# A change to a kernel

A Trainium2 kernel in Tile. Each change is traced through the code before it is run; then its result is given, and at the end why.

## The reference

~~~python
import jax, jax.numpy as jnp
from jax import lax
import numpy as np
D_MODEL = 1024
BATCH = 1
SEQ = 256
DEPTH = 2
CHUNK = 64
N_META = 16
CONV_WIDTH = 31
POOL_WINDOWS = (2, 4, 8, 16)
N_POOL_GROUPS = len(POOL_WINDOWS)
POOL_GROUP = D_MODEL // N_POOL_GROUPS
D_FF = 2816
N_EXPERTS = 8
TOP_K = 2
D_FF_EXPERT = 3584
N_MIX_A = (DEPTH + 1) // 2
N_MIX_B = DEPTH // 2
N_DENSE = (DEPTH + 1) // 2
N_MOE = DEPTH // 2
RMS_EPS = 1e-6
LN_EPS = 1e-5
kernel_name = "hybrid_conv_pool_moe_encoder"
def rms_norm(x, g):
    xf = x.astype(jnp.float32)
    y = xf * lax.rsqrt(jnp.mean(xf * xf, axis=-1, keepdims=True) + RMS_EPS)
    return y.astype(x.dtype) * g
def layer_norm(x, g, b):
    xf = x.astype(jnp.float32)
    mu = jnp.mean(xf, axis=-1, keepdims=True)
    var = jnp.mean(jnp.square(xf - mu), axis=-1, keepdims=True)
    y = (xf - mu) * lax.rsqrt(var + LN_EPS)
    return y.astype(x.dtype) * g + b
def conformer_conv(h, w_pw1, b_pw1, w_dw, b_dw, ln_g, ln_b, w_pw2, b_pw2):
    u = h @ w_pw1 + b_pw1
    a, gate = jnp.split(u, 2, axis=-1)
    u = a * jax.nn.sigmoid(gate)
    u = lax.conv_general_dilated(
        u, w_dw[:, None, :].astype(u.dtype),
        window_strides=(1,), padding=((CONV_WIDTH - 1, 0),),
        dimension_numbers=("NWC", "WIO", "NWC"),
        feature_group_count=D_MODEL) + b_dw
    u = jax.nn.silu(layer_norm(u, ln_g, ln_b))
    return u @ w_pw2 + b_pw2
def multiscale_pool(h, w_group, scale):
    B, L, _ = h.shape
    hg = h.reshape(B, L, N_POOL_GROUPS, POOL_GROUP).astype(jnp.float32)
    pos = jnp.arange(L)
    outs = []
    for gi, w in enumerate(POOL_WINDOWS):
        xg = hg[:, :, gi, :]
        cs = jnp.cumsum(xg, axis=1)
        cs_shift = jnp.pad(cs, ((0, 0), (w, 0), (0, 0)))[:, :L]
        count = jnp.minimum(pos + 1, w).astype(jnp.float32)[None, :, None]
        outs.append((cs - cs_shift) / count - xg)
    pooled = jnp.stack(outs, axis=2).astype(h.dtype)
    mixed = jnp.einsum("blgc,gcd->blgd", pooled, w_group)
    return mixed.reshape(B, L, D_MODEL) * scale
def swiglu(h, w_gate, w_up, w_down):
    return (jax.nn.silu(h @ w_gate) * (h @ w_up)) @ w_down
def moe_swiglu(h, w_router, e_gate, e_up, e_down):
    logits = (h @ w_router).astype(jnp.float32)
    top_vals, top_idx = lax.top_k(logits, TOP_K)
    top_w = jax.nn.softmax(top_vals, axis=-1)
    combine = jnp.sum(jax.nn.one_hot(top_idx, N_EXPERTS, dtype=jnp.float32)
                      * top_w[..., None], axis=-2).astype(h.dtype)
    y = jnp.zeros_like(h)
    for e in range(N_EXPERTS):
        y = y + combine[..., e:e + 1] * swiglu(h, e_gate[e], e_up[e], e_down[e])
    return y
def setup_inputs(seed: int = 0) -> dict:
    key = jax.random.key(seed)
    ks = iter(jax.random.split(key, 32))
    D = D_MODEL
    def nrm(shape, fan_in):
        return jax.random.normal(next(ks), shape, jnp.float32) * (fan_in ** -0.5)
    def gain(shape):
        return 1.0 + 0.05 * jax.random.normal(next(ks), shape, jnp.float32)
    def bias(shape):
        return 0.02 * jax.random.normal(next(ks), shape, jnp.float32)
    return {
        "x": jax.random.normal(next(ks), (BATCH, SEQ, D), jnp.float32),
        "meta_tokens": jax.random.normal(next(ks), (N_META, D), jnp.float32),
        "conv_w_pw1": nrm((N_MIX_A, D, 2 * D), D),
        "conv_b_pw1": bias((N_MIX_A, 2 * D)),
        "conv_w_dw": nrm((N_MIX_A, CONV_WIDTH, D), CONV_WIDTH),
        "conv_b_dw": bias((N_MIX_A, D)),
        "conv_ln_g": gain((N_MIX_A, D)),
        "conv_ln_b": bias((N_MIX_A, D)),
        "conv_w_pw2": nrm((N_MIX_A, D, D), D),
        "conv_b_pw2": bias((N_MIX_A, D)),
        "pool_w_group": nrm((N_MIX_B, N_POOL_GROUPS, POOL_GROUP, POOL_GROUP), POOL_GROUP),
        "pool_scale": gain((N_MIX_B, D)),
        "ffn_w_gate": nrm((N_DENSE, D, D_FF), D),
        "ffn_w_up": nrm((N_DENSE, D, D_FF), D),
        "ffn_w_down": nrm((N_DENSE, D_FF, D), D_FF),
        "moe_w_router": nrm((N_MOE, D, N_EXPERTS), D),
        "moe_w_gate": nrm((N_MOE, N_EXPERTS, D, D_FF_EXPERT), D),
        "moe_w_up": nrm((N_MOE, N_EXPERTS, D, D_FF_EXPERT), D),
        "moe_w_down": nrm((N_MOE, N_EXPERTS, D_FF_EXPERT, D), D_FF_EXPERT),
        "mix_norm_g": gain((DEPTH, D)),
        "ffn_norm_g": gain((DEPTH, D)),
        "final_norm_g": gain((D,)),
    }
def reference(x, meta_tokens,
              conv_w_pw1, conv_b_pw1, conv_w_dw, conv_b_dw, conv_ln_g, conv_ln_b,
              conv_w_pw2, conv_b_pw2,
              pool_w_group, pool_scale,
              ffn_w_gate, ffn_w_up, ffn_w_down,
              moe_w_router, moe_w_gate, moe_w_up, moe_w_down,
              mix_norm_g, ffn_norm_g, final_norm_g):
    B = x.shape[0]
    meta = jnp.broadcast_to(meta_tokens[None].astype(x.dtype), (B, N_META, D_MODEL))
    h = jnp.concatenate([meta, x], axis=1)
    for i in range(DEPTH):
        j = i // 2
        hn = rms_norm(h, mix_norm_g[i])
        if i % 2 == 0:
            h = h + conformer_conv(hn, conv_w_pw1[j], conv_b_pw1[j], conv_w_dw[j],
                                   conv_b_dw[j], conv_ln_g[j], conv_ln_b[j],
                                   conv_w_pw2[j], conv_b_pw2[j])
        else:
            h = h + multiscale_pool(hn, pool_w_group[j], pool_scale[j])
        hn = rms_norm(h, ffn_norm_g[i])
        if i % 2 == 0:
            h = h + swiglu(hn, ffn_w_gate[j], ffn_w_up[j], ffn_w_down[j])
        else:
            h = h + moe_swiglu(hn, moe_w_router[j], moe_w_gate[j], moe_w_up[j], moe_w_down[j])
    h = h[:, N_META:]
    return rms_norm(h, final_norm_g)
_drawn_inputs = setup_inputs
def setup_inputs(seed=0):
    import zlib
    import numpy as np
    out = dict(_drawn_inputs(seed))
    spreads = {}
    factors = {'conv_ln_b': 3.159}
    for name, (base, spread) in spreads.items():
        noise = np.random.default_rng([zlib.crc32(name.encode()), seed]).standard_normal(out[name].shape)
        drawn = base * np.exp(spread * noise) if base else spread * noise
        out[name] = __import__('jax').numpy.asarray(drawn.astype(out[name].dtype))
    for name, factor in factors.items():
        out[name] = (out[name] * factor).astype(out[name].dtype)
    return out
~~~

## The kernel

This version passes the check below. Parts that the changes do not touch are left out, as marked.

~~~python
import numpy as np
import concourse.bass as bass
import concourse.tile as tile
from concourse import mybir
F32 = mybir.dt.float32
F32R = mybir.dt.float32r
I32 = mybir.dt.int32
U32 = mybir.dt.uint32
AF = mybir.ActivationFunctionType
OP = mybir.AluOpType
PSUM = bass.MemoryType.PSUM
D = 1024
SEQ = 256
META = 16
T = SEQ + META
KC = D // 128
TAPS = 31
DFF = 2816
FC = DFF // 128
FH = FC // 2
NE = 8
DFE = 3584
FT = DFE // 512
WINDOWS = (2, 4, 8, 16)
RMS_EPS = 1e-6
LN_EPS = 1e-5
RAW, RAW_BUFS = 2048, 9
UNIT, W_BUFS = 1024, 6
PE_TAPS = ((4, 11), (5, TAPS), (6, TAPS), (7, TAPS))
DG = 8
POOL_AFTER = (2, 4, 6, 7)
COLS = {}
_o = 0
for _n, _w in (("b_pw1", 16), ("w_dw", KC * TAPS), ("b_dw", KC), ("ln_g", KC), ("ln_b", KC),
               ("b_pw2", KC), ("mix_g0", KC), ("mix_g1", KC), ("ffn_g0", KC), ("ffn_g1", KC),
               ("pool_scale", KC), ("w_router", KC * NE)):
    COLS[_n] = slice(_o, _o + _w)
    _o += _w
NSMALL = _o
class Weights:
    def __init__(self, nc, raw_pool, hi_pool, lo_pool, tiles):
        self.nc, self.raw_pool, self.hi_pool, self.lo_pool = nc, raw_pool, hi_pool, lo_pool
        self.tiles, self.units = tiles, []
        for i, (_, sizes) in enumerate(tiles):
            s = 0
            for n in sizes:
                self.units.append((i, s, n))
                s += n
        self.raw, self.done = {}, {}
        self.loaded = self.n_hi = self.n_lo = self.used = self.freed = 0
    def load(self, parts=False):
        if self.loaded == len(self.tiles):
            return
        src, sizes = self.tiles[self.loaded]
        t = self.raw_pool.tile([128, RAW], F32, name="raw")
        s = 0
        for n in sizes if parts else [sum(sizes)]:
            self.nc.sync.dma_start(t[:, s:s + n], src[:, s:s + n])
            s += n
        self.raw[self.loaded] = t
        self.loaded += 1
    def hi(self, upto=None):
        end = min(self.freed + W_BUFS, len(self.units))
        while self.n_hi < (end if upto is None else min(end, upto)):
            i, s, n = self.units[self.n_hi]
            hi = self.hi_pool.tile([128, UNIT], F32R, name="w_hi")
            lo = self.lo_pool.tile([128, UNIT], F32R, name="w_lo")
            self.nc.scalar.copy(hi[:, :n], self.raw[i][:, s:s + n])
            self.done[self.n_hi] = (hi[:, :n], lo[:, :n])
            self.n_hi += 1
    def lo(self):
        while self.n_lo < self.n_hi:
            i, s, n = self.units[self.n_lo]
            hi, lo = self.done[self.n_lo]
            self.nc.vector.tensor_sub(lo, self.raw[i][:, s:s + n], hi.bitcast(F32))
            self.n_lo += 1
            if self.n_lo == len(self.units) or self.units[self.n_lo][0] != i:
                del self.raw[i]
                self.load()
    def next(self):
        self.used += 1
        assert self.used <= self.n_lo
        return self.done.pop(self.used - 1)
    def release(self, n=1):
        self.freed += n
        self.hi()
def body(tc, xT, w_pw1, w_pw2, w_gu, w_dn, w_pool, m_gate, m_up, m_down, small, final_g, out):
    from contextlib import ExitStack
    nc = tc.nc
    PE, ACT, DVE, POOL = nc.tensor, nc.scalar, nc.vector, nc.gpsimd
    ctx = ExitStack()
    def pool(stack, name, bufs=1, **kw):
        return stack.enter_context(tc.tile_pool(name=name, bufs=bufs, reuse_waits="tile", **kw))
    ctx.enter_context(tc.manual_schedule())
    consts = pool(ctx, "consts")
    raw_pool = pool(ctx, "raw", RAW_BUFS)
    hi_pool = pool(ctx, "whi", W_BUFS)
    lo_pool = pool(ctx, "wlo", W_BUFS)
    sm = consts.tile([128, NSMALL], F32)
    nc.scalar.dma_start(sm, small)
    def col(name, i):
        return sm[:, COLS[name]][:, i:i + 1]
    hs = ctx.enter_context(ExitStack())
    hp = pool(hs, "hp", side="right")
    dense = ctx.enter_context(ExitStack())
    act = pool(dense, "act", side="right")
    tmp = pool(dense, "tmp", 2, side="right")
    h = hp.tile([128, KC, T], F32, name="h")
    for k in range(0, KC, 2):
        nc.sync.dma_start(h[:, k:k + 2], xT[:, k:k + 2])
    tiles = []
    for j in range(KC):
        tiles.append((w_pw1[j], [1024, 1024]))
    for j in range(KC // 2):
        tiles.append((w_pw2[j], [1024, 1024]))
    for s in range(2):
        for f in range(FH):
            tiles.append((w_gu[s * FH + f], [1024, 1024]))
        for m in range(KC):
            tiles.append((w_dn[s, m], [768, 640]))
            if s == 1 and m in POOL_AFTER:
                tiles.append((w_pool[POOL_AFTER.index(m)], [512]))
    steps = [(e, f) for e in range(NE) for f in range(FT)]
    def moe_tile(w, i):
        e, f = steps[i]
        for p in range(2):
            tiles.append((w[e, f, p], [1024, 1024]))
    for i in range(len(steps)):
        moe_tile(m_gate, i)
        moe_tile(m_up, i)
        if i:
            moe_tile(m_down, i - 1)
    moe_tile(m_down, len(steps) - 1)
    W = Weights(nc, raw_pool, hi_pool, lo_pool, tiles)
    for i in range(RAW_BUFS):
        W.load(parts=i < 2)
    diff = consts.tile([128, SEQ], F32)
    POOL.iota(diff, pattern=[[1, SEQ]], base=0, channel_multiplier=-1,
              allow_small_or_imprecise_dtypes=True)
    diff_m = consts.tile([META, META], F32)
    POOL.iota(diff_m, pattern=[[1, META]], base=META, channel_multiplier=-1,
              allow_small_or_imprecise_dtypes=True)
    slots = consts.tile([128, 128], F32)
    POOL.iota(slots, pattern=[[1, 128]], base=0, channel_multiplier=0,
              allow_small_or_imprecise_dtypes=True)
    mean = consts.tile([128, 128], F32)
    DVE.memset(mean, 1.0 / D)
    avg = consts.tile([128, 128], F32)
    DVE.memset(avg, 1.0 / 128)
    neg_avg = consts.tile([128, 128], F32)
    DVE.memset(neg_avg, -1.0 / 128)
    ones = consts.tile([128, 128], F32)
    DVE.memset(ones, 1.0)
    eps = consts.tile([128, 2], F32)
    DVE.memset(eps[:, 0:1], RMS_EPS)
    DVE.memset(eps[:, 1:2], LN_EPS)
    ident = consts.tile([128, 128], F32)
    DVE.tensor_scalar(ident, diff[:, :128], 0.0, None, op0=OP.is_equal)
    before = consts.tile([128, 128], F32)
    DVE.tensor_scalar(before, diff[:, :128], 0.0, None, op0=OP.is_gt)
    wr = consts.tile([128, KC, NE], F32)
    spare = consts.tile([128, 1], F32)
    def table(func):
        ACT.activation(spare, eps[:, 0:1], func)
    def rsqrt(dst, ms, e, scratch, n, p=128):
        ev = RMS_EPS if e == 0 else LN_EPS
        s = scratch.tile([p, n], F32, name="rs_s", bufs=1)
        ACT.activation(s, ms, AF.Sqrt, bias=eps[:p, e:e + 1])
        r0 = scratch.tile([p, n], F32, name="rs_r", bufs=1)
        DVE.reciprocal(r0, s)
        t1 = scratch.tile([p, n], F32, name="rs_t", bufs=1)
        DVE.scalar_tensor_tensor(t1, r0, -0.5, r0, op0=OP.mult, op1=OP.mult)
        DVE.scalar_tensor_tensor(t1, ms, ev, t1, op0=OP.add, op1=OP.mult)
        DVE.scalar_tensor_tensor(dst, t1, 1.5, r0, op0=OP.add, op1=OP.mult)
    def mm3(ps, w, x, first, last):
        PE.matmul(ps, lhsT=w[0], rhs=x[0], start=first, stop=False)
        PE.matmul(ps, lhsT=w[0], rhs=x[1], start=False, stop=False)
        PE.matmul(ps, lhsT=w[1], rhs=x[0], start=False, stop=last)
    xh = act.tile([128, KC, T], F32R, name="xh")
    xl = act.tile([128, KC, T], F32R, name="xl")
    rstd = act.tile([128, T], F32, name="rstd")
    def split(hi, lo, src):
        ACT.copy(hi, src)
        DVE.tensor_sub(lo, src, hi.bitcast(F32))
    def scaled_hi(k, src, g):
        ACT.activation(xh[:, k], src, AF.Copy, scale=g)
    def scaled_lo(k, src, g):
        DVE.scalar_tensor_tensor(xl[:, k], src, g, xh[:, k].bitcast(F32), op0=OP.mult,
                                 op1=OP.subtract)
    def blocks(w, n):
        return [t.rearrange("p (k m) -> p k m", k=n) for t in w]
    def column(psum, behind):
        ps = psum.tile([128, T], F32, name="mm")
        wh, wl = blocks(W.next(), KC)
        for k in range(KC):
            mm3(ps, (wh[:, k], wl[:, k]), (xh[:, k], xl[:, k]), k == 0, k == KC - 1)
        W.release()
        behind(ps)
        W.lo()
    def square(src, **kw):
        sq = tmp.tile([128, T], F32, name="sq", bufs=4)
        ACT.activation(sq, src, AF.Square, **kw)
        return sq
    def add_mean(ps, n, x):
        PE.matmul(ps, lhsT=mean, rhs=x, start=(n == 0), stop=(n == KC - 1))
    with ExitStack() as cs:
        cv = pool(cs, "cv", side="right")
        dg_pool = pool(cs, "dg", 4, side="right")
        psum = pool(cs, "cps", 5, space=PSUM)
        pstat = pool(cs, "cst", 1, space=PSUM)
        u = cv.tile([128, KC, TAPS - 1 + T], F32, name="u")
        v = cv.tile([128, KC, T], F32, name="v")
        POOL.memset(u[:, :, :TAPS - 1], 0.0)
        for k in range(KC):
            scaled_hi(k, h[:, k], col("mix_g0", k))
            scaled_lo(k, h[:, k], col("mix_g0", k))
        W.hi(1)
        W.lo()
        ms = pstat.tile([128, T], F32, name="ms")
        active, done, tap_i = [], [], [0]
        def taps(n):
            for _ in range(n):
                if not active:
                    return
                tap_i[0] += 1
                i = tap_i[0] % min(len(active), 3)
                c, j = active[i]
                w = col("w_dw", c * TAPS + j)
                if j == 0:
                    DVE.tensor_scalar(v[:, c], u[:, c, 0:T], w, col("b_dw", c), op0=OP.mult,
                                      op1=OP.add)
                else:
                    DVE.scalar_tensor_tensor(v[:, c], u[:, c, j:j + T], w, v[:, c], op0=OP.mult,
                                             op1=OP.add)
                if j == TAPS - 1:
                    done.append(c)
                    active.pop(i)
                else:
                    active[i] = (c, j + 1)
        pe_taps = [(c, j) for c, n in PE_TAPS for j in range(n)]
        pe_taps = [pe_taps[i:i + DG] for i in range(0, len(pe_taps), DG)]
        diags = []
        def build_diags():
            if not pe_taps:
                return
            group = pe_taps.pop(0)
            t = dg_pool.tile([128, DG, 128], F32, name="dg")
            for i, (c, j) in enumerate(group):
                ACT.activation(t[:, i], ident, AF.Copy, scale=col("w_dw", c * TAPS + j))
            diags.append((group, t))
        sig = {}
        def glu_gate(c, ps):
            if c == 0:
                W.hi(2)
                W.lo()
                for k in range(KC):
                    add_mean(ms, k, square(h[:, k]))
                rsqrt(rstd, ms, 0, tmp, T)
                W.hi()
                W.lo()
            a = tmp.tile([128, T], F32, name="hn")
            DVE.tensor_mul(a, ps, rstd)
            sig[c] = tmp.tile([128, T], F32, name="sig")
            ACT.activation(sig[c], a, AF.Sigmoid, bias=col("b_pw1", KC + c))
        def glu(c, ps):
            b = tmp.tile([128, T], F32, name="hn")
            DVE.tensor_mul(b, ps, rstd)
            DVE.scalar_tensor_tensor(u[:, c, TAPS - 1:], b, col("b_pw1", c), sig.pop(c), op0=OP.add,
                                     op1=OP.mult)
        on_pe = dict(PE_TAPS)
        for c in range(KC):
            column(psum, lambda ps: glu_gate(c, ps))
            taps(2)
            column(psum, lambda ps: glu(c, ps))
            if c not in on_pe:
                active.append((c, 0))
            taps(3)
            if c >= 4:
                build_diags()
        mu = pstat.tile([128, T], F32, name="mu")
        msq = pstat.tile([128, T], F32, name="ms")
        z0 = cv.tile([128, T], F32, name="z0")
        z = lambda c: z0 if c == 0 else v[:, c]
        cm, n_sum, shifted = [], [0], []
        def shift():
            while cm and done:
                c = done.pop(0)
                DVE.tensor_sub(z(c), v[:, c], cm[0])
                shifted.append((c, square(z(c))))
        def sums():
            while shifted:
                c, sq = shifted.pop(0)
                add_mean(msq, n_sum[0], sq)
                add_mean(mu, n_sum[0], z(c))
                n_sum[0] += 1
        pc = {}
        while diags:
            group, t = diags.pop(0)
            for i, (c, j) in enumerate(group):
                if j == 0:
                    pc[c] = psum.tile([128, T], F32, name="mm")
                whole = on_pe[c] == TAPS
                end = j == on_pe[c] - 1
                PE.matmul(pc[c], lhsT=t[:, i], rhs=u[:, c, j:j + T], start=(j == 0),
                          stop=end and not whole)
                if end:
                    b = col("b_dw", c)
                    if whole:
                        PE.matmul(pc[c], lhsT=neg_avg, rhs=v[:, 0], start=False, stop=True)
                        shifted.append((c, square(pc[c], bias=b)))
                    ACT.activation(v[:, c], pc[c], AF.Identity, bias=b)
                    if not whole:
                        active.append((c, on_pe[c]))
                    elif not cm:
                        cm.append(pstat.tile([128, T], F32, name="cm"))
                        PE.matmul(cm[0], lhsT=avg, rhs=v[:, 0], start=True, stop=True)
            build_diags()
            taps(DG)
            shift()
            if len(shifted) > 1:
                sums()
        taps(KC * TAPS)
        shift()
        table(AF.Sqrt)
        sums()
        d2 = tmp.tile([128, T], F32, name="hn")
        ACT.activation(d2, mu, AF.Square)
        var = tmp.tile([128, T], F32, name="sig")
        DVE.tensor_sub(var, msq, d2)
        rsqrt(rstd, var, 1, tmp, T)
        table(AF.Silu)
        dr = cv.tile([128, T], F32, name="dr")
        DVE.tensor_mul(dr, mu, rstd)
        for k in range(KC):
            n = tmp.tile([128, T], F32, name="hn")
            DVE.tensor_mul(n, z(k), rstd)
            DVE.tensor_sub(n, n, dr)
            s = tmp.tile([128, T], F32, name="sig")
            ACT.activation(s, n, AF.Silu, scale=col("ln_g", k), bias=col("ln_b", k))
            split(xh[:, k], xl[:, k], s)
        def mixed(m, ps):
            DVE.scalar_tensor_tensor(h[:, m], ps, col("b_pw2", m), h[:, m], op0=OP.add, op1=OP.add)
        ws = [blocks(W.next(), KC) for _ in range(4)]
        ps4 = [psum.tile([128, T], F32, name="mm") for _ in range(4)]
        for k in range(KC):
            for m in range(4):
                wh, wl = ws[m]
                mm3(ps4[m], (wh[:, k], wl[:, k]), (xh[:, k], xl[:, k]), k == 0, k == KC - 1)
        W.release(4)
        for m in range(4):
            mixed(m, ps4[m])
        W.lo()
        for m in range(4, KC):
            column(psum, lambda ps: mixed(m, ps))
    h3 = h[:, :, META:]
    toks = ((0, META, 128), (1, META + 128, 128), (2, 0, META))
    po = pool(dense, "po", side="right")
    y_t = po.tile([128, 2, D], F32, name="y_t")
    y_m = po.tile([META, D], F32, name="y_m")
    band = po.tile([128, 4, SEQ], F32R, name="band")
    band_m = po.tile([META, 4, META], F32R, name="band_m")
    def make_band(dst, diff, n, scratch):
        c0 = scratch.tile([n[0], n[1]], F32, name="b0", bufs=1)
        eq = scratch.tile([n[0], n[1]], F32, name="b1", bufs=1)
        DVE.tensor_scalar(eq, diff, 0.0, None, op0=OP.is_equal)
        for i, w in enumerate(WINDOWS):
            DVE.tensor_scalar(c0, diff, 0.0, 1.0 / w, op0=OP.is_ge, op1=OP.mult)
            DVE.scalar_tensor_tensor(c0, diff, float(w), c0, op0=OP.is_lt, op1=OP.mult)
            DVE.tensor_sub(dst[:, i], c0, eq)
    with ExitStack() as cs:
        ff = pool(cs, "ff", side="right")
        psum = pool(cs, "fps", 3, space=PSUM)
        pstat = pool(cs, "fst", 1, space=PSUM)
        ppool = pool(cs, "fpt", 2, space=PSUM)
        gh = ff.tile([128, FH, T], F32R, name="gh")
        gl = ff.tile([128, FH, T], F32R, name="gl")
        ms = pstat.tile([128, T], F32, name="ms")
        for k in range(KC):
            scaled_hi(k, h[:, k], col("ffn_g0", k))
            scaled_lo(k, h[:, k], col("ffn_g0", k))
        sl = {}
        def gate(s, f, ps):
            if s == 0 and f == 0:
                for k in range(KC):
                    add_mean(ms, k, square(h[:, k]))
                rsqrt(rstd, ms, 0, tmp, T)
            a = tmp.tile([128, T], F32, name="hn")
            DVE.tensor_mul(a, ps, rstd)
            sl[f] = tmp.tile([128, T], F32, name="sig")
            ACT.activation(sl[f], a, AF.Silu)
        def up(f, ps):
            b = tmp.tile([128, T], F32, name="hn")
            DVE.tensor_mul(b, ps, rstd)
            DVE.tensor_mul(b, b, sl.pop(f))
            split(gh[:, f], gl[:, f], b)
        st = pstat.tile([128, 3], F32, name="st")
        sqs = {}
        def pool_sums(m):
            for b, t0, n in toks:
                PE.matmul(st[:n, b:b + 1], lhsT=sqs[m][:, t0:t0 + n], rhs=mean[:, 0:1],
                          start=(m == 0 and b == 0), stop=(m == KC - 1 and b == 2),
                          skip_group_check=True)
        def pool_products(g):
            wh, wl = blocks(W.next(), 2)
            pt = ppool.tile([128, 2, 256], F32, name="pt")
            pm = ppool.tile([META, 256], F32, name="pm", bufs=1)
            for b, t0, n in toks:
                ps = pm if b == 2 else pt[:, b]
                for c in range(2):
                    k = 2 * g + c
                    x = (xh[:, k, t0:t0 + n], xl[:, k, t0:t0 + n])
                    mm3(ps, x, (wh[:, c], wl[:, c]), c == 0, c == 1)
            W.release()
            d = slice(g * 256, g * 256 + 256)
            ACT.copy(y_t[:, :, d], pt)
            ACT.copy(y_m[:, d], pm)
            W.lo()
        for s in range(2):
            for f in range(FH):
                column(psum, lambda ps: gate(s, f, ps))
                column(psum, lambda ps: up(f, ps))
            if s == 0:
                make_band(band, diff, (128, SEQ), ff)
                make_band(band_m, diff_m, (META, META), ff)
                for k in range(KC):
                    DVE.tensor_scalar(wr[:, k], sm[:, COLS["w_router"]][:, k * NE:(k + 1) * NE],
                                      col("ffn_g1", k), None, op0=OP.mult)
            else:
                table(AF.Sqrt)
            for m in range(KC):
                ps = psum.tile([128, T], F32, name="mm")
                for k0, n in ((0, 6), (6, 5)):
                    wh, wl = blocks(W.next(), n)
                    for k in range(n):
                        mm3(ps, (wh[:, k], wl[:, k]), (gh[:, k0 + k], gl[:, k0 + k]),
                            k0 + k == 0, k0 + k == FH - 1)
                    W.release()
                    if k0 == 0:
                        W.lo()
                DVE.tensor_add(h[:, m], ps, h[:, m])
                if s == 1:
                    g = col("mix_g1", m)
                    scaled_hi(m, h[:, m], g)
                    scaled_lo(m, h[:, m], g)
                    sqs[m] = square(h[:, m])
                W.lo()
                if s == 1:
                    if m:
                        pool_sums(m - 1)
                    if m in POOL_AFTER and m < KC - 1:
                        pool_products(POOL_AFTER.index(m))
        pool_sums(KC - 1)
        pool_products(3)
        rst = po.tile([128, 3], F32, name="rst")
# ... lines 455 to 457 left out
    xth = res.tile([128, 2, D], F32R, name="xth")
    xtl = res.tile([128, 2, D], F32R, name="xtl")
    rc = res.tile([128, 2, NE, 2], F32, name="rc")
    posm = res.tile([128, 2, NE], F32, name="posm")
    cnt_i = res.tile([128, 1], I32, name="cnt_i")
    rt = pool(ctx, "rt")
    with ExitStack() as cs:
        yp = pool(cs, "yp", side="right")
        psum = pool(cs, "pps", 2, space=PSUM)
        ptr = pool(cs, "ptr", 4, space=PSUM)
        pacc = pool(cs, "pacc", 1, space=PSUM)
        yh, yl = (t.rearrange("p k t -> p (k t)")[:, :2 * D].rearrange("p (b d) -> p b d", b=2)
                  for t in (xh, xl))
        ymh = yp.tile([META, D], F32R, name="ymh")
        yml = yp.tile([META, D], F32R, name="yml")
        lgT = pacc.tile([NE, SEQ], F32, name="lgT")
        sst = pacc.tile([128, 2], F32, name="sst")
        tr = {}
        def weigh(d):
            d = slice(d * 512, d * 512 + 512)
            for hi, lo, src, r in ((yh[:, 0, d], yl[:, 0, d], y_t[:, 0, d], rst[:, 0:1]),
                                   (yh[:, 1, d], yl[:, 1, d], y_t[:, 1, d], rst[:, 1:2]),
                                   (ymh[:, d], yml[:, d], y_m[:, d], rst[:META, 2:3])):
                ACT.activation(hi, src, AF.Copy, scale=r)
                DVE.scalar_tensor_tensor(lo, src, r, hi.bitcast(F32), op0=OP.mult, op1=OP.subtract)
        def window(m):
            d = slice(m * 128, m * 128 + 128)
            g = m // 2
            ps = psum.tile([128, SEQ], F32, name="po")
            PE.matmul(ps, lhsT=yh[:, 0, d], rhs=band[:, g], start=True, stop=False)
            PE.matmul(ps, lhsT=yl[:, 0, d], rhs=band[:, g], start=False, stop=False)
            PE.matmul(ps[:, 128:], lhsT=yh[:, 1, d], rhs=band[:, g, :128], start=False, stop=False)
            PE.matmul(ps[:, 128:], lhsT=yl[:, 1, d], rhs=band[:, g, :128], start=False, stop=False)
            PE.matmul(ps[:, :META], lhsT=ymh[:, d], rhs=band_m[:, g], start=False, stop=False)
            PE.matmul(ps[:, :META], lhsT=yml[:, d], rhs=band_m[:, g], start=False, stop=True)
            DVE.scalar_tensor_tensor(h3[:, m], ps, col("pool_scale", m), h3[:, m],
                                     op0=OP.mult, op1=OP.add)
            sq = tmp.tile([128, T], F32, name="sq", bufs=4)[:, :SEQ]
            ACT.activation(sq, h3[:, m], AF.Square)
            return sq
        def to_tokens(m, sq):
            PE.matmul(lgT, lhsT=wr[:, m], rhs=h3[:, m], start=(m == 0), stop=(m == KC - 1))
            for t in range(2):
                if m % 4 == 0:
                    tr[t] = ptr.tile([128, 512], F32, name="tr")
                PE.transpose(tr[t][:, m % 4 * 128:(m % 4 + 1) * 128],
                             h3[:, m, t * 128:(t + 1) * 128], ident)
            for t in range(2):
                PE.matmul(sst[:, t:t + 1], lhsT=sq[:, t * 128:(t + 1) * 128], rhs=mean[:, 0:1],
                          start=(m == 0 and t == 0), stop=(m == KC - 1 and t == 1),
                          skip_group_check=True)
        def token_split(half):
            s = slice(half * 512, half * 512 + 512)
            for t in range(2):
                split(xth[:, t, s], xtl[:, t, s], tr[t])
        weigh(0)
        last = None
        for m in range(KC):
            if m == 2:
# ... lines 517 to 524 left out
        lgs = rt.tile([NE, SEQ], F32, name="lgs")
        DVE.tensor_copy(lgs, lgT)
        pl = psum.tile([128, 2, NE], F32, name="po")
        for t in range(2):
            PE.transpose(pl[:, t], lgs[:, t * 128:(t + 1) * 128], ident[:NE, :NE])
        lg = rt.tile([128, 2, NE], F32, name="lg")
        DVE.tensor_copy(lg, pl)
        m8 = rt.tile([128, 2, 8], F32, name="m8")
        ix = rt.tile([128, 2, 8], U32, name="ix")
        ixf = rt.tile([128, 2, 8], F32, name="ixf")
# ... lines 535 to 538 left out
        oh = rt.tile([128, 2, 2, NE], F32, name="oh")
        sel = rt.tile([128, 2, NE], F32, name="sel")
        for t in range(2):
            for r in range(2):
                DVE.tensor_scalar(oh[:, t, r], slots[:, :NE], ixf[:, t, r:r + 1], None,
                                  op0=OP.is_equal)
        DVE.tensor_add(sel, oh[:, :, 0], oh[:, :, 1])
        pp = psum.tile([128, 3, NE], F32, name="po")
        PE.matmul(pp[:, 0], lhsT=before, rhs=sel[:, 0], start=True, stop=True)
        PE.matmul(pp[:, 1], lhsT=before, rhs=sel[:, 1], start=True, stop=False)
        PE.matmul(pp[:, 1], lhsT=ones, rhs=sel[:, 0], start=False, stop=True)
        PE.matmul(pp[:, 2], lhsT=ones, rhs=sel[:, 0], start=True, stop=False)
        PE.matmul(pp[:, 2], lhsT=ones, rhs=sel[:, 1], start=False, stop=True)
        token_split(1)
        DVE.scalar_tensor_tensor(posm, pp[:, 0:2], 1.0, sel, op0=OP.add, op1=OP.mult)
        DVE.tensor_scalar(posm, posm, -1.0, None, op0=OP.add)
        mst = rt.tile([128, 2], F32, name="mst")
        DVE.tensor_copy(mst, sst)
        mxc = rt.tile([128, 1], F32, name="mxc")
        DVE.reduce_max(mxc, pp[:, 2], axis=mybir.AxisListType.X)
        DVE.tensor_copy(cnt_i, mxc)
    def factors_of_tokens():
        rst = rt.tile([128, 2], F32, name="rst3")
        rsqrt(rst, mst, 0, rt, 2)
        dl = rt.tile([128, 2], F32, name="dl")
        DVE.tensor_sub(dl, m8[:, :, 1], m8[:, :, 0])
        DVE.tensor_mul(dl, dl, rst)
        ex = rt.tile([128, 2], F32, name="ex")
        ACT.activation(ex, dl, AF.Exp)
        den = rt.tile([128, 2], F32, name="den")
        DVE.tensor_scalar(den, ex, 1.0, None, op0=OP.add)
        wt = rt.tile([128, 2, 2], F32, name="wt")
        DVE.reciprocal(wt[:, :, 0], den)
        DVE.tensor_mul(wt[:, :, 1], wt[:, :, 0], ex)
        for t in range(2):
            DVE.tensor_scalar(rc[:, t, :, 0], oh[:, t, 0], wt[:, t, 0:1], None, op0=OP.mult)
            DVE.scalar_tensor_tensor(rc[:, t, :, 0], oh[:, t, 1], wt[:, t, 1:2], rc[:, t, :, 0],
                                     op0=OP.mult, op1=OP.add)
            DVE.tensor_copy(rc[:, t, :, 1], rst[:, t:t + 1].to_broadcast([128, NE]))
        table(AF.Silu)
    dense.close()
    hs.close()
    yacc = pool(ctx, "acc").tile([128, 2, D], F32, name="yacc")
    def assign(P, e, base):
        for t in range(2):
            if base:
                DVE.tensor_scalar(P[:, t], slots, float(base), posm[:, t, e:e + 1], op0=OP.add,
                                  op1=OP.is_equal)
            else:
                DVE.tensor_scalar(P[:, t], slots, posm[:, t, e:e + 1], None, op0=OP.is_equal)
    def gather(P, e, pm, xgh, xgl, PT, cr, base):
        def features(kk):
            ps = pm.tile([128, 512], F32, name="m")
# ... lines 592 to 599 left out
            for k in range(2):
                g = col("ffn_g1", kk + k)
                s = ps[:, k * 128:(k + 1) * 128]
                ACT.activation(xgh[:, kk + k], s, AF.Copy, scale=g)
                DVE.scalar_tensor_tensor(xgl[:, kk + k], s, g, xgh[:, kk + k].bitcast(F32),
                                         op0=OP.mult, op1=OP.subtract)
        def factors():
            ps = pm.tile([128, 512], F32, name="m")
            for t in range(2):
                PE.transpose(ps[:, t * 128:(t + 1) * 128], P[:, t].bitcast(F32), ident)
            for t in range(2):
                PE.matmul(ps[:, 256:258], lhsT=P[:, t].bitcast(F32), rhs=rc[:, t, e],
                          start=(t == 0), stop=(t == 1))
            ACT.copy(PT, ps[:, :256])
            DVE.tensor_copy(cr, ps[:, 256:258])
        return ([lambda: assign(P, e, base)]
                + [lambda kk=kk: features(kk) for kk in range(0, KC, 2)] + [factors])
    def scatter(py, PT, cr, pm, ws):
        yh = ws.tile([128, D], F32R, name="yh", bufs=1)
        yl = ws.tile([128, D], F32R, name="yl", bufs=1)
        def weigh(s):
            ACT.activation(yh[:, s], py[:, s], AF.Copy, scale=cr[:, 0:1])
            DVE.scalar_tensor_tensor(yl[:, s], py[:, s], cr[:, 0:1], yh[:, s].bitcast(F32),
                                     op0=OP.mult, op1=OP.subtract)
        def add(t, s):
            ps = pm.tile([128, 512], F32, name="m")
            PE.matmul(ps, lhsT=PT[:, t * 128:(t + 1) * 128], rhs=yh[:, s], start=True, stop=False)
            PE.matmul(ps, lhsT=PT[:, t * 128:(t + 1) * 128], rhs=yl[:, s], start=False, stop=True)
            DVE.tensor_add(yacc[:, t, s], ps, yacc[:, t, s])
# ... lines 629 to 631 left out
    with ExitStack() as cs:
# ... lines 633 to 637 left out
        experts, side = {}, []
        def beside():
            W.release()
            if side:
                side.pop(0)()
            W.lo()
        def start_expert(e):
            P = ws.tile([128, 2, 128], F32R, name="P")
            x = tuple(ws.tile([128, KC, 128], F32R, name=n) for n in ("xgh", "xgl"))
            PT = ws.tile([128, 256], F32R, name="PT")
            cr = ws.tile([128, 2], F32, name="cr")
            experts[e] = (*x, PT, cr)
            return gather(P, e, pm, *x, PT, cr, 0)
        def project(ps, e, mid=None):
            xgh, xgl = experts[e][:2]
            for k in range(KC):
                if k % 2 == 0:
                    wh, wl = blocks(W.next(), 2)
                if k == 4 and mid:
                    mid()
                PE.matmul(ps, lhsT=xgh[:, k], rhs=wh[:, k % 2], start=(k == 0), stop=False)
                PE.matmul(ps, lhsT=xgl[:, k], rhs=wh[:, k % 2], start=False, stop=False)
                PE.matmul(ps, lhsT=xgh[:, k], rhs=wl[:, k % 2], start=False, stop=(k == KC - 1))
                if k % 2 and k < KC - 1:
                    beside()
        def flip(h_t):
            ps = pm.tile([128, 512], F32, name="m")
            for j in range(4):
                PE.transpose(ps[:, j * 128:(j + 1) * 128], h_t[:, j * 128:(j + 1) * 128], ident)
            hh = ws.tile([128, 512], F32R, name="hh")
            hl = ws.tile([128, 512], F32R, name="hl")
            split(hh, hl, ps)
            return hh, hl
        def down(py, hh, hl, f):
            for j in range(4):
                wh, wl = W.next()
                a, b = hh[:, j * 128:(j + 1) * 128], hl[:, j * 128:(j + 1) * 128]
                first, last = f == 0 and j == 0, f == FT - 1 and j == 3
                for s in range(2):
                    s = slice(s * 512, s * 512 + 512)
                    PE.matmul(py[:, s], lhsT=a, rhs=wh[:, s], start=first, stop=False)
                    PE.matmul(py[:, s], lhsT=b, rhs=wh[:, s], start=False, stop=False)
                    PE.matmul(py[:, s], lhsT=a, rhs=wl[:, s], start=False, stop=last)
                beside()
# ... lines 682 to 689 left out
        prev = py = None
        for e, f in steps:
            pg = pg_pool.tile([128, 512], F32, name="pg")
# ... lines 693 to 695 left out
            sl = ws.tile([128, 512], F32, name="sl")
# ... lines 697 to 699 left out
            pu = pu_pool.tile([128, 512], F32, name="pu")
            project(pu, e)
            ht = ws.tile([128, 512], F32, name="ht")
# ... lines 703 to 707 left out
            if prev:
                pe, pf = prev[1]
                if pf == 0:
                    py = py_pool.tile([128, D], F32, name="py")
# ... lines 712 to 720 left out
    with tc.If(count > 128), ExitStack() as cs:
# ... lines 722 to 725 left out
        for e in range(NE):
            P = ws.tile([128, 2, 128], F32R, name="P")
            xg = ws.tile([128, KC, 128], F32, name="xg")
            xgh = ws.tile([128, KC, 128], F32R, name="xgh")
            xgl = ws.tile([128, KC, 128], F32R, name="xgl")
            PT = ws.tile([128, 256], F32R, name="PT")
            cr = ws.tile([128, 2], F32, name="cr")
# ... lines 733 to 735 left out
            py = py_pool.tile([128, D], F32, name="py")
            for f in range(FT):
                prod = []
                for src in (m_gate, m_up):
                    ps = pm.tile([128, 512], F32, name="p")
                    for k in range(KC):
                        if k % 4 == 0:
                            w = wp.tile([128, 2048], F32, name="w")
# ... lines 744 to 747 left out
                sl = ws.tile([128, 512], F32, name="sl")
                ACT.activation(sl, prod[0], AF.Silu, scale=cr[:, 1:2])
                ht = ws.tile([128, 512], F32, name="ht")
                DVE.scalar_tensor_tensor(ht, prod[1], cr[:, 1:2], sl, op0=OP.mult, op1=OP.mult)
                ps = pm.tile([128, 512], F32, name="m")
                for j in range(4):
                    PE.transpose(ps[:, j * 128:(j + 1) * 128], ht[:, j * 128:(j + 1) * 128], ident)
                hT = ws.tile([128, 512], F32, name="hT")
                ACT.copy(hT, ps)
                for j in range(4):
                    if j % 2 == 0:
                        w = wp.tile([128, 2, D], F32, name="w")
# ... lines 760 to 767 left out
    with ExitStack() as cs:
        fp = pool(cs, "fin", 2)
        grow = fp.tile([128, D], F32, name="grow", bufs=1)
        nc.scalar.dma_start(grow, bass.AP(tensor=final_g.tensor, offset=final_g.offset,
                                          ap=[[0, 128], [1, D]]))
        for t in range(2):
            o = fp.tile([128, D], F32, name="o")
            ssq = fp.tile([128, 1], F32, name="ssq")
            ACT.activation(o, yacc[:, t], AF.Square, accum_out=ssq)
            mst = fp.tile([128, 1], F32, name="mst")
            DVE.tensor_scalar(mst, ssq, 1.0 / D, None, op0=OP.mult)
            r = fp.tile([128, 1], F32, name="r")
            rsqrt(r, mst, 0, fp, 1)
            o2 = fp.tile([128, D], F32, name="o2")
# ... lines 782 to 816 left out
def kernel(**inputs):
    import concourse.bacc as bacc
    from concourse.bass_utils import run_bass_kernel_spmd
    nc = bacc.Bacc("TRN2", target_bir_lowering=False, num_devices=1)
    arrays = layout({n: np.asarray(v) for n, v in inputs.items()})
    aps = {n: nc.dram_tensor(n, a.shape, mybir.dt.from_np(a.dtype), kind="ExternalInput").ap()
           for n, a in arrays.items()}
    out = nc.dram_tensor("out_0", (SEQ, D), F32, kind="ExternalOutput").ap()
    with tile.TileContext(nc) as tc:
        body(tc, out=out, **aps)
    r = run_bass_kernel_spmd(nc, [arrays], core_ids=[0])
    return r.results[0]["out_0"].reshape(1, SEQ, D)
~~~

## The check

Each version is built for the chip and then run in the instruction-level simulator with its race detector on. The run must end, and the outputs must be finite and agree with the reference within bounds. A version can fail by a data race, a semaphore race, a deadlock, NaN or inf, wrong values, a read of memory that it has not written, or a refusal by the build. The simulator fills memory that was never written with NaN and refuses most reads of bytes that still belong to an earlier tile. Tile gives a tile its slot at its first write; tiles of one tag take their slots in the order in which the code first writes them, while other ready work may be reordered; a deadlock over slots is found when the kernel is built. The race detector takes semaphore waits and drains, with what follows from them, as order. Queue order serves between TensorE's matmuls and transposes, except in the row-tile case below; on another engine it does not order a compute instruction's write after an earlier compute instruction's read, whatever the distance. It also counts as data races, when nothing orders them, two engines on one PSUM bank and 32-partition quadrant, reads included; two matmuls from different row tiles of one tiling mode into one bank and quadrant; and two Pool instructions in which different Q7 cores both read or both write the same 16 partitions, the cores being counted from each operand's start partition. A wait on an engine's compute instruction covers its earlier compute instructions. Most reads of SBUF or PSUM bytes last written under another tensor's name are refused, padding included.

## Change 1, to the kernel above

~~~diff
--- before.py
+++ after.py
@@ -26,8 +26,9 @@
 LN_EPS = 1e-5
 RAW, RAW_BUFS = 2048, 9
 UNIT, W_BUFS = 1024, 6
-PE_TAPS = ((4, 11), (5, TAPS), (6, TAPS), (7, TAPS))
+PE_TAPS = ((4, 7), (5, TAPS), (6, TAPS), (7, TAPS))
 DG = 8
+ABOUT = 5
 POOL_AFTER = (2, 4, 6, 7)
 COLS = {}
 _o = 0
@@ -189,11 +190,11 @@
                                  op1=OP.subtract)
     def blocks(w, n):
         return [t.rearrange("p (k m) -> p k m", k=n) for t in w]
-    def column(psum, behind):
+    def column(psum, behind, x=(xh, xl)):
         ps = psum.tile([128, T], F32, name="mm")
         wh, wl = blocks(W.next(), KC)
         for k in range(KC):
-            mm3(ps, (wh[:, k], wl[:, k]), (xh[:, k], xl[:, k]), k == 0, k == KC - 1)
+            mm3(ps, (wh[:, k], wl[:, k]), (x[0][:, k], x[1][:, k]), k == 0, k == KC - 1)
         W.release()
         behind(ps)
         W.lo()
@@ -205,7 +206,8 @@
         PE.matmul(ps, lhsT=mean, rhs=x, start=(n == 0), stop=(n == KC - 1))
     with ExitStack() as cs:
         cv = pool(cs, "cv", side="right")
-        dg_pool = pool(cs, "dg", 4, side="right")
+        dgs = cs.enter_context(ExitStack())
+        dg_pool = pool(dgs, "dg", 4, side="right")
         psum = pool(cs, "cps", 5, space=PSUM)
         pstat = pool(cs, "cst", 1, space=PSUM)
         u = cv.tile([128, KC, TAPS - 1 + T], F32, name="u")
@@ -216,6 +218,8 @@
             scaled_lo(k, h[:, k], col("mix_g0", k))
         W.hi(1)
         W.lo()
+        for k in range(KC):
+            ACT.activation(v[:, k], h[:, k], AF.Square)
         ms = pstat.tile([128, T], F32, name="ms")
         active, done, tap_i = [], [], [0]
         def taps(n):
@@ -223,7 +227,7 @@
                 if not active:
                     return
                 tap_i[0] += 1
-                i = tap_i[0] % min(len(active), 3)
+                i = tap_i[0] % min(len(active), 3 if done else 2)
                 c, j = active[i]
                 w = col("w_dw", c * TAPS + j)
                 if j == 0:
@@ -251,13 +255,10 @@
         sig = {}
         def glu_gate(c, ps):
             if c == 0:
-                W.hi(2)
                 W.lo()
                 for k in range(KC):
-                    add_mean(ms, k, square(h[:, k]))
+                    add_mean(ms, k, v[:, k])
                 rsqrt(rstd, ms, 0, tmp, T)
-                W.hi()
-                W.lo()
             a = tmp.tile([128, T], F32, name="hn")
             DVE.tensor_mul(a, ps, rstd)
             sig[c] = tmp.tile([128, T], F32, name="sig")
@@ -274,13 +275,13 @@
             column(psum, lambda ps: glu(c, ps))
             if c not in on_pe:
                 active.append((c, 0))
-            taps(3)
+            taps(2)
             if c >= 4:
                 build_diags()
         mu = pstat.tile([128, T], F32, name="mu")
         msq = pstat.tile([128, T], F32, name="ms")
         z0 = cv.tile([128, T], F32, name="z0")
-        z = lambda c: z0 if c == 0 else v[:, c]
+        z = lambda c: z0 if c == ABOUT else v[:, c]
         cm, n_sum, shifted = [], [0], []
         def shift():
             while cm and done:
@@ -299,21 +300,23 @@
             for i, (c, j) in enumerate(group):
                 if j == 0:
                     pc[c] = psum.tile([128, T], F32, name="mm")
-                whole = on_pe[c] == TAPS
                 end = j == on_pe[c] - 1
+                about = end and c > ABOUT
                 PE.matmul(pc[c], lhsT=t[:, i], rhs=u[:, c, j:j + T], start=(j == 0),
-                          stop=end and not whole)
+                          stop=end and not about)
                 if end:
                     b = col("b_dw", c)
-                    if whole:
-                        PE.matmul(pc[c], lhsT=neg_avg, rhs=v[:, 0], start=False, stop=True)
+                    if about:
+                        PE.matmul(pc[c], lhsT=neg_avg, rhs=v[:, ABOUT], start=False, stop=True)
                         shifted.append((c, square(pc[c], bias=b)))
                     ACT.activation(v[:, c], pc[c], AF.Identity, bias=b)
-                    if not whole:
-                        active.append((c, on_pe[c]))
-                    elif not cm:
-                        cm.append(pstat.tile([128, T], F32, name="cm"))
-                        PE.matmul(cm[0], lhsT=avg, rhs=v[:, 0], start=True, stop=True)
+                    if on_pe[c] < TAPS:
+                        active.append((c, j + 1))
+                    elif c == ABOUT:
+                        done.append(c)
+            if ABOUT in done and not cm:
+                cm.append(pstat.tile([128, T], F32, name="cm"))
+                PE.matmul(cm[0], lhsT=avg, rhs=v[:, ABOUT], start=True, stop=True)
             build_diags()
             taps(DG)
             shift()
@@ -323,6 +326,10 @@
         shift()
         table(AF.Sqrt)
         sums()
+        dgs.close()
+        sx = pool(cs, "sx", side="right")
+        sh = sx.tile([128, KC, T], F32R, name="sh")
+        slo = sx.tile([128, KC, T], F32R, name="slo")
         d2 = tmp.tile([128, T], F32, name="hn")
         ACT.activation(d2, mu, AF.Square)
         var = tmp.tile([128, T], F32, name="sig")
@@ -331,27 +338,33 @@
         table(AF.Silu)
         dr = cv.tile([128, T], F32, name="dr")
         DVE.tensor_mul(dr, mu, rstd)
-        for k in range(KC):
-            n = tmp.tile([128, T], F32, name="hn")
-            DVE.tensor_mul(n, z(k), rstd)
-            DVE.tensor_sub(n, n, dr)
-            s = tmp.tile([128, T], F32, name="sig")
-            ACT.activation(s, n, AF.Silu, scale=col("ln_g", k), bias=col("ln_b", k))
-            split(xh[:, k], xl[:, k], s)
+        s = None
+        for k in range(KC + 1):
+            prev = s
+            if k < KC:
+                n = tmp.tile([128, T], F32, name="hn")
+                DVE.tensor_mul(n, z(k), rstd)
+                DVE.tensor_sub(n, n, dr)
+                s = tmp.tile([128, T], F32, name="sig")
+                ACT.activation(s, n, AF.Silu, scale=col("ln_g", k), bias=col("ln_b", k))
+            if k:
+                split(sh[:, k - 1], slo[:, k - 1], prev)
         def mixed(m, ps):
             DVE.scalar_tensor_tensor(h[:, m], ps, col("b_pw2", m), h[:, m], op0=OP.add, op1=OP.add)
+            scaled_hi(m, h[:, m], col("ffn_g0", m))
+            scaled_lo(m, h[:, m], col("ffn_g0", m))
         ws = [blocks(W.next(), KC) for _ in range(4)]
         ps4 = [psum.tile([128, T], F32, name="mm") for _ in range(4)]
         for k in range(KC):
             for m in range(4):
                 wh, wl = ws[m]
-                mm3(ps4[m], (wh[:, k], wl[:, k]), (xh[:, k], xl[:, k]), k == 0, k == KC - 1)
+                mm3(ps4[m], (wh[:, k], wl[:, k]), (sh[:, k], slo[:, k]), k == 0, k == KC - 1)
         W.release(4)
         for m in range(4):
             mixed(m, ps4[m])
         W.lo()
         for m in range(4, KC):
-            column(psum, lambda ps: mixed(m, ps))
+            column(psum, lambda ps: mixed(m, ps), (sh, slo))
     h3 = h[:, :, META:]
     toks = ((0, META, 128), (1, META + 128, 128), (2, 0, META))
     po = pool(dense, "po", side="right")
@@ -375,9 +388,6 @@
         gh = ff.tile([128, FH, T], F32R, name="gh")
         gl = ff.tile([128, FH, T], F32R, name="gl")
         ms = pstat.tile([128, T], F32, name="ms")
-        for k in range(KC):
-            scaled_hi(k, h[:, k], col("ffn_g0", k))
-            scaled_lo(k, h[:, k], col("ffn_g0", k))
         sl = {}
         def gate(s, f, ps):
             if s == 0 and f == 0:
~~~

### Trace

1. Hunks in order.
- Constants: `PE_TAPS` gives chunk 4 seven TensorE taps instead of 11; `ABOUT = 5` is new.
- `column` takes `x=(xh, xl)`.
- Pool `dg` moves into its own stack `dgs` inside `cs`.
- `v[:, k]` first receives the squares of `h`.
- `taps` picks with modulus `3 if done else 2`.
- `glu_gate` drops two `W.hi` calls and one `W.lo`, and reads `v` in place of `sq` tiles.
- `taps(3)` becomes `taps(2)`.
- `z0` belongs to chunk 5, not 0.
- Diagonal loop: `about`, the `done.append(c)` for chunk 5, and a moved `cm`.
- `dgs.close()`, then pool `sx` with `sh` and `slo`.
- Norm loop: skewed by one trip, splitting into `sh`/`slo`.
- `mixed` now writes `xh`/`xl` for the FFN; the pw2 matmuls read `sh`/`slo`; the FFN's own scaling loop goes.

2. Tap groups. Chunk 4 has indices 0-6, chunk 5 7-37, chunk 6 38-68, chunk 7 69-99: 100 taps, 13 groups, the last with four. The last `dg` tile is written in four of eight blocks, and `enumerate(group)` reads only those four. Four groups are built for c = 4..7, then one per trip after the popped group's matmuls, so four slots suffice.

3. Squares in `v`. Does a later write hit `v` before the mean is taken? `ACT.activation(v[:, k], h[:, k], AF.Square)` is followed by `add_mean(ms, k, v[:, k])` at the first column. Chunk 0 becomes active only after `glu(0)`, so the tap with j == 0 overwrites `v[:, 0]` later in the code; chunks 4-7 are overwritten by Identity later still. Those are tracked write-after-read accesses on one tile, so Tile emits the waits. The operand is F32 as `sq` was.

4. Removed `W` calls. After `W.hi(1)`, `n_hi` = 1. Column 0 runs `W.release()` first: `freed` = 1, end = 7, so `n_hi` = 7 before `behind`. The old `W.hi(2)` and `W.hi()` did nothing there. The remaining `W.lo()` makes `n_lo` = 7, and the second column's `next` needs 2. No wait is lost.

5. Tap schedule, by hand. The column loop makes 2 taps at c = 0 and 4 for each of c = 1..7: 30 taps. Taps 1-4 go to chunk 0; 5-30 alternate between chunks 1 and 0, giving chunk 0 17 and chunk 1 13. Group 0 ends chunk 4's part and appends `(4, 7)`. After groups 0-2 chunk 0 has 29, chunk 1 25. In group 3, tap 58 finishes chunk 0; `done` = [0], and the modulus becomes 3. Taps 59-62 go to chunks 3, 1, 2, 3.

6. Group 4 (indices 32-39) ends chunk 5: Identity writes `v[:, 5]`, `done` = [0, 5], and `cm` is formed from `v[:, ABOUT]`. Taps 63-70 finish chunk 1 at tap 69. `shift()` then takes 0, 5, 1.

7. Could `shift` make more than four `sq` tiles before `sums` reads any? At group 4 there are three, and `len(shifted) > 1` calls `sums`. Then `done` is empty and chunks 2 and 3 alternate from 3 and 5. Chunk 6 ends in group 8: one `sq` waits. In group 11 tap 121 finishes chunk 3 and tap 126 finishes chunk 2: `shifted` = [6, 3, 2], three tiles, and `sums` runs. Group 12 adds 7; after the draining `taps`, 4 follows: two tiles. The peak is three of four slots, so no slot cycle forms.

8. `n_sum` runs over 0, 5, 1, 6, 3, 2, 7, 4: eight entries, so start at 0 and stop at 7 each occur once in `mu` and `msq`. Chunk 5 enters once only, since `about` is false for it.

9. Values. For chunks 6 and 7, `pc` accumulates 31 taps plus `neg_avg` times `v[:, 5]`, which already has its bias; Identity adds that chunk's own bias, giving the conv output minus `cm`. The others subtract `cm[0]`. Chunk 5's shifted form goes to `z0`, so `v[:, 5]` is still unshifted when groups 8 and 12 read it. All eight `z(c)` are shifted by the same per-token value, and layer norm is unaffected by that. Chunk 4 continues at j + 1 = 7, where `u[:, 4, 7:]` is the next tap, and the bias is not added again. Correct.

10. PSUM groups. Each `pc` is one `mm` tile, 1088 bytes in its own bank; chunks 4 and 5 stop at their last tap, 6 and 7 at the `neg_avg` matmul. Banks: five `mm`, plus `ms`, `mu`, `cm`, eight in all.

11. Space with `sx`. Left side: consts about 6592, raw 73728, `w_hi` and `w_lo` 49152: 129472 bytes. Right: `hp` 8704, `act` 18496, `tmp` 11968, `cv` 20544, `sx` 17408: 77120. The total of 206592 lies about 6,200 below the Trainium skill's usable SBUF of about 208 KiB (224 KiB less the 16 KiB descriptor scratch).

12. Is `dg` the top right-side pool when closed? The right order is `hp`, `act`, `tmp`, `cv`, `dg`; the pools opened after it in `cs` are PSUM. All `diags` have been consumed and their matmuls traced. `sx` takes the place, and `sh`'s first write must wait for the matmuls that read `dg`, which the release covers. `cs` then closes `sx` before `cv`. `dr` is taken from `cv` while another pool is above it, just as `z0` is while `dg` is open.

13. Skewed loop, `sig` with two slots. Trip 0 writes s0 and splits nothing, with `prev` None and `if k` false. Trip 1 writes s1 in `var`'s slot, whose readers in `rsqrt` are earlier, and splits s0. Trip 2 writes s2 in s0's slot, freed by trip 1's split. Trip 8 writes none and splits s7 into index 7. `hn` holds n for one trip, read by the Silu of that trip. All eight blocks of `sh` and `slo` are written before the pw2 matmuls.

14. `mixed` writing `xh`/`xl` while pw2 still runs. Would pw2 read the new values? No: both `mm3(ps4[m], ..., (sh[:, k], slo[:, k]), ...)` and `column(..., (sh, slo))` use the new tiles. The last readers of the old `xh` are the pw1 columns, all traced earlier, so the write-after-read waits are formed. The FFN finds `xh[:, m]` for m = 0..7 written from the final `h[:, m]` with `ffn_g0`, the same product as the removed loop; its `square(h)` and `rstd` stay.

15. Queue order in `mixed`: ScalarE's `W.hi` copies precede it and wait for traced matmuls; its scale waits for VectorE's add, and `scaled_lo` waits for that scale. The following `W.lo` needs the earlier copies. Every edge points backward in code order, so there is no cycle.

16. Left-out lines lie after the dense part and are untouched. No fault was found. The riskiest new access is `sh` over the closed `dg` slots, closed by the drained `while diags` loop before `dgs.close()` and Tile's release tracking; next is the count of `sq` tiles, closed at three. The forecast is a pass.

Verdict before the run: it passes the check (chance of passing: 90 in 100).

### Result

The version passed the check.

## Why change 1 passed

A near version gave wrong values:

~~~text
output 0 (1, 256, 1024): relative error 2.283e-02 (under 2e-2 is asked for); farthest at (0, 206, 773): 0.7201331853866577 for -0.1536204069852829
~~~

From that version to this one:

~~~diff
--- before.py
+++ after.py
@@ -29,4 +29,5 @@
 PE_TAPS = ((4, 7), (5, TAPS), (6, TAPS), (7, TAPS))
 DG = 8
+ABOUT = 5
 POOL_AFTER = (2, 4, 6, 7)
 COLS = {}
@@ -227,5 +228,5 @@
                     return
                 tap_i[0] += 1
-                i = tap_i[0] % min(len(active), 3)
+                i = tap_i[0] % min(len(active), 3 if done else 2)
                 c, j = active[i]
                 w = col("w_dw", c * TAPS + j)
@@ -281,5 +282,5 @@
         msq = pstat.tile([128, T], F32, name="ms")
         z0 = cv.tile([128, T], F32, name="z0")
-        z = lambda c: z0 if c == 0 else v[:, c]
+        z = lambda c: z0 if c == ABOUT else v[:, c]
         cm, n_sum, shifted = [], [0], []
         def shift():
@@ -300,19 +301,21 @@
                 if j == 0:
                     pc[c] = psum.tile([128, T], F32, name="mm")
-                whole = on_pe[c] == TAPS
                 end = j == on_pe[c] - 1
+                about = end and c > ABOUT
                 PE.matmul(pc[c], lhsT=t[:, i], rhs=u[:, c, j:j + T], start=(j == 0),
-                          stop=end and not whole)
+                          stop=end and not about)
                 if end:
                     b = col("b_dw", c)
-                    if whole:
-                        PE.matmul(pc[c], lhsT=neg_avg, rhs=v[:, 0], start=False, stop=True)
+                    if about:
+                        PE.matmul(pc[c], lhsT=neg_avg, rhs=v[:, ABOUT], start=False, stop=True)
                         shifted.append((c, square(pc[c], bias=b)))
                     ACT.activation(v[:, c], pc[c], AF.Identity, bias=b)
-                    if not whole:
-                        active.append((c, on_pe[c]))
-                    elif not cm:
-                        cm.append(pstat.tile([128, T], F32, name="cm"))
-                        PE.matmul(cm[0], lhsT=avg, rhs=v[:, 0], start=True, stop=True)
+                    if on_pe[c] < TAPS:
+                        active.append((c, j + 1))
+                    elif c == ABOUT:
+                        done.append(c)
+            if ABOUT in done and not cm:
+                cm.append(pstat.tile([128, T], F32, name="cm"))
+                PE.matmul(cm[0], lhsT=avg, rhs=v[:, ABOUT], start=True, stop=True)
             build_diags()
             taps(DG)
~~~

The easiest place to break is the reference that every chunk is shifted by: it must be the same finished array at every read. Here `ABOUT = 5` names a chunk whose 31 taps all run on TensorE. `ACT.activation(v[:, c], pc[c], AF.Identity, bias=b)` writes it, and `cm` is formed only under `if ABOUT in done and not cm`. Nothing overwrites `v[:, 5]` before chunks 6 and 7 read it, since the shifted copy goes to `z0`.

The near version used `v[:, 0]`, built by vector taps, and formed `cm` when chunk 5 ended, without asking whether chunk 0 was done. By the code, with 30 taps in the columns and modulus 3, chunk 0 has 14. Groups 0 to 3 bring 62 taps in all and chunk 0 to 24 of 31. Chunk 5 and `cm` took that partial sum, while chunks 6 and 7 took the finished one. Layer norm cancels only a common shift, so finite wrong values are the likely result; the message gives 2.283e-02 but names no line.

Tile orders the accesses as traced, so every read was synchronised, and those for chunk 5 and `cm` were still too early. In the earlier passing kernel 78 taps came before the group ending chunk 5, and chunk 0's last fell exactly on tap 78.

On a chip. No chip run of this version is shown, and a pass in the simulator leaves that open.

The trace in hindsight. The forecast was right. Steps 6 and 9 decided it: `cm` comes from finished `v[:, ABOUT]`, and all eight chunks use that one shift. No step that decides the result proved false. Step 16 misplaced the left-out lines: 455 to 457, 517 to 524 and 535 to 538 come before `dense.close()`, not after the dense part, though all lie after the last hunk. Recounted: 30 column taps, chunk 0 finished at tap 58, chunk 1 at 69, chunk 3 at 121, chunk 2 at 126, at most three waiting `sq` tiles, and 206592 bytes. Step 16 ranked the `sh` space as riskiest, whereas the near version broke at the reference's completeness. By step 5's count the modulus change alone would also have finished chunk 0 before group 4 (not run). Step 12 leaned on unprinted pool release behaviour; the pass settles it for the simulator. No step rested on left-out lines.

To carry over. When a change alters how many taps run before a point that reads an accumulated array, count that array's taps up to the read, because tracked dependencies order the accesses as written and do not check that the sum is complete.
